# A change to a kernel

A Trainium2 kernel in raw Bass. Each change is traced through the code before it is run; then its result is given, and at the end why.

## The inputs

From the reference program:

~~~python
D_MODEL = 1024
BATCH = 1
SEQ = 1024
DEPTH = 1
D_MIX = D_MODEL
D_HGRN = D_MIX // 2
D_CONV = D_MIX - D_HGRN
HGRN_HEAD_DIM = 128
HGRN_HEADS = D_HGRN // HGRN_HEAD_DIM
CHUNK = 64
CONV_WIDTH = 31
CONV_PAD = CONV_WIDTH // 2
N_IN = 5 * D_HGRN + 2 * D_CONV
PEER_HEADS = 8
PEER_KEYS = 128
PEER_EXPERTS = PEER_KEYS * PEER_KEYS
PEER_TOPK = 16
PEER_DKEY = 256
PEER_HALF = PEER_DKEY // 2
PEER_BLOCK = 128
EPS = 1e-6
kernel_name = 'hgrn2_conformer_peer_hybrid_encoder'
_drawn_inputs = setup_inputs
def setup_inputs(seed: int = 0) -> dict:
    key = jax.random.key(seed)
    ks = jax.random.split(key, 24)
    nrm = jax.random.normal
    f32 = jnp.float32
    Dm = D_MODEL
    return {
        'x': nrm(ks[0], (BATCH, SEQ, Dm), f32),
        'c': nrm(ks[1], (BATCH, Dm), f32),
        'ada_w': nrm(ks[2], (DEPTH, Dm, 6 * Dm), f32) * (0.5 * Dm ** -0.5),
        'ada_b': nrm(ks[3], (DEPTH, 6 * Dm), f32) * 0.02,
        'norm_mix_g': 1.0 + 0.05 * nrm(ks[4], (DEPTH, Dm), f32),
        'w_in': nrm(ks[5], (DEPTH, Dm, N_IN), f32) * Dm ** -0.5,
        'lb_gamma_fwd': 0.1 * nrm(ks[6], (DEPTH + 1, D_HGRN), f32),
        'lb_gamma_bwd': 0.1 * nrm(ks[7], (DEPTH + 1, D_HGRN), f32),
        'hgrn_norm_g': 1.0 + 0.05 * nrm(ks[8], (DEPTH, D_HGRN), f32),
        'conv_w': nrm(ks[9], (DEPTH, CONV_WIDTH, D_CONV), f32) * CONV_WIDTH ** -0.5,
        'conv_b': 0.02 * nrm(ks[10], (DEPTH, D_CONV), f32),
        'conv_ln_g': 1.0 + 0.05 * nrm(ks[11], (DEPTH, D_CONV), f32),
        'conv_ln_b': 0.02 * nrm(ks[12], (DEPTH, D_CONV), f32),
        'w_out': nrm(ks[13], (DEPTH, D_MIX, Dm), f32) * D_MIX ** -0.5,
        'norm_ffn_g': 1.0 + 0.05 * nrm(ks[14], (DEPTH, Dm), f32),
        'peer_wq': nrm(ks[15], (DEPTH, Dm, PEER_HEADS * PEER_DKEY), f32) * Dm ** -0.5,
        'peer_keys1': nrm(ks[16], (DEPTH, PEER_KEYS, PEER_HALF), f32) * PEER_HALF ** -0.5,
        'peer_keys2': nrm(ks[17], (DEPTH, PEER_KEYS, PEER_HALF), f32) * PEER_HALF ** -0.5,
        'peer_u': nrm(ks[18], (DEPTH, PEER_EXPERTS, Dm), f32) * Dm ** -0.5,
        'peer_v': nrm(ks[19], (DEPTH, PEER_EXPERTS, Dm), f32),
        'final_ada_w': nrm(ks[20], (Dm, 2 * Dm), f32) * (0.5 * Dm ** -0.5),
        'final_ada_b': 0.02 * nrm(ks[21], (2 * Dm,), f32),
        'final_norm_g': 1.0 + 0.05 * nrm(ks[22], (Dm,), f32),
    }
def setup_inputs(seed=0):
    import zlib
    import numpy as np
    out = dict(_drawn_inputs(seed))
    spreads = {}
    factors = {'norm_mix_g': 2.798,
     'lb_gamma_fwd': 8.0,
     'lb_gamma_bwd': 8.0,
     'hgrn_norm_g': 3.813,
     'conv_b': 16.163,
     'conv_ln_g': 11.946,
     'conv_ln_b': 29.683,
     'norm_ffn_g': 3.073}
    for name, (base, spread) in spreads.items():
        noise = np.random.default_rng([zlib.crc32(name.encode()), seed]).standard_normal(out[name].shape)
        drawn = base * np.exp(spread * noise) if base else spread * noise
        out[name] = __import__('jax').numpy.asarray(drawn.astype(out[name].dtype))
    for name, factor in factors.items():
        out[name] = (out[name] * factor).astype(out[name].dtype)
    return out
~~~

## The kernel

This version passes the check below. Parts that the changes do not touch are left out, as marked.

~~~python
from contextlib import ExitStack
import numpy as np
import concourse.bass as bass
from concourse import mybir
F32 = mybir.dt.float32
BF16 = mybir.dt.bfloat16
F32R = mybir.dt.float32r
U32 = mybir.dt.uint32
I32 = mybir.dt.int32
ALU = mybir.AluOpType
ACT = mybir.ActivationFunctionType
AX = mybir.AxisListType
P = 128
T = 1024
D = 1024
DC = D // P
HALF = 512
HEADS = 4
CHUNK = 64
# ... lines 20 to 33 left out
NB = T // P
WT = 32
EPS = 1e-6
LOWEST = -3.0e38
COL = {}
# ... lines 39 to 45 left out
KB = 1024
BASE = 16512
R0 = BASE
F0 = BASE + 128 * KB
# ... lines 50 to 53 left out
def two(ap):
    return ap.rearrange("p (h t) -> p h t", h=2)
def rev(ap, back):
    return ap[:, ::-1] if back else ap
def constants(nc, m, io, sem):
    dma = sem("cols_in")
    with nc.Block() as block:
        @block.sync
        def _(sp):
            sp.dma_start(m.cols[:, :], io["cols"]).then_inc(dma, 16)
            sp.dma_start(m.keysT[:, :, :], io["keysT"]).then_inc(dma, 16)
            sp.wait_ge(dma, 32)
# ... lines 66 to 71 stand in the diff
            pool.memset(m.mask[:, :, :], 1)
            pool.drain()
            pool.affine_select(out=m.ident[:, :], in_=m.ident[:, :], compare_op=ALU.not_equal, fill=1.0,
# ... lines 75 to 85 left out
def step1(nc, m, io, sem):
    at = m.at
# ... lines 88 to 90 left out
    sq = at("s1_sq", [P, 2, T], F32, F0 + 32 * KB)
    r = at("s1_r", [P, T], F32, F0 + 48 * KB)
    raw = at("s1_raw", [P, 2, T], F32, F0 + 40 * KB)
    lbt = at("s1_lbt", [P, 8, HEADS], F32, F0 + 61 * KB)
    col = m.col
    ctx = ExitStack()
    with ctx:
        ps_mod = ctx.enter_context(nc.psum_tensor("s1_mod", [P, 2 * DC], F32))
        ps_row = [ctx.enter_context(nc.psum_tensor(f"s1_row{v}", [P, D], F32)) for v in range(2)]
        ps_ss = ctx.enter_context(nc.psum_tensor("s1_ss", [P, T], F32))
        x_in = [sem(f"s1_x_in{k}") for k in range(DC)]
        ada_in = [sem(f"s1_ada_in{k}") for k in range(4)]
        cact_done, sq_ready, sq_used = sem("s1_cact"), sem("s1_sq_r"), sem("s1_sq_u")
        row_ready, row_taken = sem("s1_row_r"), sem("s1_row_t")
        ss_ready, inv_ready, r_ready, mod_ready = sem("s1_ss"), sem("s1_inv"), sem("s1_r_s"), sem("s1_mod_r")
# ... lines 106 to 109 left out
        def _(sp):
            for k in range(DC):
                sp.dma_start(x[:, k, :], io["xT"][k]).then_inc(x_in[k], 16)
            for n in range(4):
                v, ks = n // 2, slice(n % 2 * 4, n % 2 * 4 + 4)
                sp.dma_start(ada[:, v, ks, :], io["ada"][v][:, ks, :]).then_inc(ada_in[n], 16)
            sp.wait_ge(sq_used, DC)
            for n in range(2):
                sp.dma_start(raw[:, n, :], io["w_in"][n].rearrange("p k m -> p (k m)")).then_inc(w_in[n], 16)
        @block.scalar
        def _(act):
            act.activation(m.cact[:, :], col("c"), ACT.Silu).then_inc(cact_done, 1)
            for k in range(DC):
                act.wait_ge(x_in[k], 16)
                if k >= 2:
                    act.wait_ge(sq_used, k - 1)
                act.activation(sq[:, k % 2, :], x[:, k, :], ACT.Square).then_inc(sq_ready, 1)
# ... lines 127 to 129 left out
            act.activation(r[:, :], r[:, :], ACT.Sqrt).then_inc(r_ready, 1)
# ... lines 131 to 147 left out
        def _(pe):
# ... lines 149 to 155 left out
            mm2.then_inc(ss_ready, 1)
# ... lines 157 to 173 left out
        def _(dve):
# ... lines 175 to 182 left out
            dve.wait_ge(ss_ready, 1)
            dve.tensor_scalar(r[:, :], ps_ss[:, :], 1.0 / D, EPS, ALU.mult, ALU.add)
            dve.drain()
            dve.reciprocal(r[:, :], r[:, :]).then_inc(inv_ready, 1)
# ... lines 187 to 203 left out
            dve.scalar_tensor_tensor(m.mods[:, 1, :], m.mods[:, 1, :], 1.0, col("g_mix"), ALU.add, ALU.mult)
            dve.drain()
            def remainder(k):
                dve.wait_ge(hi_ready, k + 1)
                dve.tensor_tensor(m.hn_lo[:, :, k, :], two(x[:, k, :]), m.hn_hi[:, :, k, :].bitcast(F32), ALU.subtract)
            for k in range(DC):
                dve.tensor_scalar(x[:, k, :], x[:, k, :], m.mods[:, 1, k:k + 1],
                                  m.mods[:, 0, k:k + 1], ALU.mult, ALU.add).then_inc(y_ready, 1)
                if k >= 2:
                    remainder(k - 2)
            for k in range(DC - 2, DC):
                remainder(k)
class Weights:
    def __init__(self, m, sem, name, raw_at):
        self.raw = [m.at(f"{name}_raw{s}", [P, DC, P], F32, raw_at + s * 4 * KB) for s in range(2)]
        self.hi, self.lo = m.w_hi, m.w_lo
        self.arrived = [sem(f"{name}_arrived{s}") for s in range(2)]
        self.rounded, self.split, self.used = sem(f"{name}_rounded"), sem(f"{name}_split"), sem(f"{name}_used")
    def begin(self, pe):
        for s in range(2):
            pe.sem_inc(self.arrived[s], 16)
        for count, start in ((self.rounded, 2), (self.split, 4), (self.used, 2)):
            pe.sem_inc(count, start)
    def load(self, sp, pair, s, src):
        sp.wait_ge(self.split, pair * 2 + s + 1)
        sp.dma_start(self.raw[s][:, :, :], src).then_inc(self.arrived[s], 16)
    def round(self, act, pair, s):
        act.wait_ge(self.arrived[s], pair * 16 + 16)
        act.wait_ge(self.used, pair * 2 + s + 1)
        act.activation(self.hi[s][:, :, :], self.raw[s][:, :, :], ACT.Copy).then_inc(self.rounded, 1)
    def remainder(self, pool, pair, s):
        pool.wait_ge(self.rounded, pair * 2 + s + 1)
        pool.tensor_tensor(self.lo[s][:, :, :], self.raw[s][:, :, :], self.hi[s][:, :, :].bitcast(F32),
# ... lines 237 to 251 stand in the diff
    h.low = [m.at(f"head_low{d}", [P, T], F32, F0 + W * d) for d in range(2)]
    h.kk = [m.at(f"head_k{d}", [P, T], F32, F0 + W * (2 + d)) for d in range(2)]
    h.q, h.vT = (m.at(f"head_{n}", [P, T], F32, F0 + W * k) for n, k in (("q", 4), ("vT", 5)))
    return h
def step2(nc, m, io, sem):
    at, col = m.at, m.col
    A_SLOTS, A_PER = 5, 12
    head0 = m.head
    f = F0 + 28 * KB
# ... lines 261 to 265 left out
    e = R0 + 80 * KB
    ada = at("s2_ada", [P, A_SLOTS, D], F32, e)
    vec = at("s2_vec", [P, 6, D], F32, e + 20 * KB)
    sq = [at(f"s2_sq{s}", [P, T], F32, (e + 44 * KB, f + 38 * KB)[s]) for s in range(2)]
    ctx = ExitStack()
    with ctx:
        w = Weights(m, sem, "s2w", f + 30 * KB)
        ps = [ctx.enter_context(nc.psum_tensor(f"s2_ps{s}", [P, T], F32)) for s in range(2)]
        ps_mu = ctx.enter_context(nc.psum_tensor("s2_mu", [P, T], F32))
        ps_var = ctx.enter_context(nc.psum_tensor("s2_var", [P, T], F32))
        sig_ready, glu_done = sem("s2_sig_r"), sem("s2_glu")
        conv_done, mu_ready, d_ready, sq_ready, sq_used = (sem(f"s2_{n}") for n in ("conv", "mu", "d", "sqr", "squ"))
        var_ready, inv_ready, r_ready, xr, stored = (sem(f"s2_{n}") for n in ("var", "inv", "r_s", "xr", "out"))
# ... lines 279 to 281 left out
        evac = sem("s2_evac")
        H0 = 2 * CONV_C
        block = ctx.enter_context(nc.Block())
        @block.sync
        def _(sp):
# ... lines 287 to 289 left out
            def rows(items):
                for n in items:
# ... lines 292 to 294 left out
                    sp.dma_start(ada[:, n % A_SLOTS, :], io["ada"][2 + v][:, k, :]).then_inc(ada_in[n % A_SLOTS], 16)
# ... lines 296 to 303 left out
        def _(act):
            def sigmoid(c):
                act.wait_ge(w.used, c * 2 + 3)
                act.wait_ge(glu_done, c + 1)
                act.activation(sig[:, :], ps[0][:, :], ACT.Sigmoid).then_inc(sig_ready, 1)
            def take(n):
                act.wait_ge(w.used, H0 + n + 3)
# ... lines 311 to 318 left out
                act.drain().then_inc(evac, 1)
            def take_row(v):
                act.wait_ge(row_ready, v + 1)
                act.activation(vec[0:1, v, :], (ps_mu, ps_var)[v % 2][0:1, :], ACT.Copy).then_inc(row_taken, 1)
            act.sem_inc(sig_ready, 1)
# ... lines 324 to 342 left out
            for c in range(CONV_C):
                act.wait_ge(xr, c + 1)
                lg, lb = COL["ln_g"][0] + c, COL["ln_b"][0] + c
                act.activation(acc[:, c, :], acc[:, c, :], ACT.Silu, scale=m.cols[:, lg:lg + 1],
                               bias=m.cols[:, lb:lb + 1])
# ... lines 348 to 356 left out
        def _(pe):
# ... lines 358 to 400 left out
            for c in range(CONV_C):
                pe.wait_ge(sq_ready, c + 1)
# ... lines 403 to 408 left out
        def _(dve):
            dve.sem_inc(glu_done, 1)
# ... lines 411 to 413 left out
            bias = m.cols[:, COL["conv_b"][0]:COL["conv_b"][1]]
            for c in range(CONV_C):
                dve.wait_ge(sig_ready, c + 2)
                dve.wait_ge(w.used, c * 2 + 4)
                dve.tensor_tensor(hp[:, PAD:PAD + T], ps[1][:, :], sig[:, :], ALU.mult).then_inc(glu_done, 1)
# ... lines 419 to 439 left out
            dve.reciprocal(r[:, :], r[:, :]).then_inc(inv_ready, 1)
# ... lines 441 to 443 left out
def step3(nc, m, io, sem):
    at = m.at
    W = 4 * KB
# ... lines 447 to 456 left out
    st = [at(f"s3_st{d}", [P, NB, P], F32, e + 16 * KB + W * d) for d in range(2)]
    kt = [at(f"s3_kt{d}", [P, NB, P], F32, e + 24 * KB + W * d) for d in range(2)]
    sq = at("s3_sq", [P, T], F32, e + 24 * KB)
    r = at("s3_r", [P, T], F32, e + 41 * KB)
    dec = at("s3_dec", [P, 2, NCH], F32, e + 32 * KB)
    g = at("s3_g", [P, T], F32, f[6])
# ... lines 463 to 469 stand in the diff
        k_ready = [sem(f"s3_k_r{d}") for d in range(2)]
        log_ready = [sem(f"s3_log{d}") for d in range(2)]
# ... lines 472 to 476 left out
        q_ready, v_ready, g_ready = sem("s3_q_r"), sem("s3_v_r"), sem("s3_g_r")
        v_turned, vtok_ready = sem("s3_vturn"), sem("s3_vtok_r")
# ... lines 479 to 485 stand in the diff
        def allowed(quad, d):
            t0 = quad // 2 * CHUNK + (quad % 2 * 32 if d == 0 else 0)
            t1 = quad // 2 * CHUNK + (CHUNK if d == 0 else quad % 2 * 32 + 32)
            return slice(32 * quad, 32 * quad + 32), t0, t1
        def place(part, d, odd, i):
            first = odd if d == 0 else 1 - odd
# ... lines 492 to 498 stand in the diff
        def _(sp):
            with sp.Fori(1, NT // 2) as n:
                for s in range(2):
# ... lines 502 to 515 stand in the diff
            pool.drain()
            pool.memset(reset[:, 0::CHUNK], 0.0)
            for d in range(2):
                pool.memset(st[d][:, :, :], 0.0)
                pool.memset(state[d][:, 0, :], 0.0)
            pool.drain().then_inc(const, 1)
# ... lines 522 to 531 stand in the diff
                n = tile_of(kind, h)
                if 0 in ks:
                    w.ready(pe, n // 2, n % 2)
                    if n >= 2:
                        pe.wait_ge(evac, n - 1)
                mm = project(pe, ps[n % 2], w.hi[n % 2], w.lo[n % 2], m.hn_hi, m.hn_lo, ks)
                if DC - 1 in ks:
                    mm.then_inc(w.used, 1)
# ... lines 540 to 542 left out
            def recurrence(h):
                count = [0, 0]
                def batch(i, make):
                    b = i % 2
                    if 9 * h + count[b]:
                        pe.wait_ge(pm_used[b], 9 * h + count[b])
# ... lines 549 to 551 left out
                    mm.then_inc(pm_ready[b], 1)
                pe.wait_ge(v_ready, h + 1)
                if h:
                    pe.wait_ge(o_copied, h)
                    pe.wait_ge(sq_ready, h)
# ... lines 557 to 587 left out
                for b in range(2):
                    pe.wait_ge(pm_used[b], 9 * h + 8)
# ... lines 590 to 597 left out
                mm.then_inc(o_ready, 1)
            def sums(h):
                pe.wait_ge(sq_ready, h + 1)
                for b in range(2):
                    pe.matmul(pm[b][:, :], m.ones[:, :], sq[:, b * HALF:(b + 1) * HALF],
                              start=True, stop=True).then_inc(pm_ready[b], 1)
            w.begin(pe)
            project_tiles(1, "ff", "fb", "q")
            for h in range(HEADS):
                recurrence(h)
                if h + 2 < HEADS:
                    project_tiles(h + 2, "ff")
                    sums(h)
                    project_tiles(h + 2, "fb", "q")
# ... lines 612 to 618 stand in the diff
                if n < NT + 2:
                    w.round(act, n // 2, n % 2)
            def forget(h, d):
                n = tile_of(("ff", "fb")[d], h)
                act.wait_ge(w.used, n + 3)
                if h:
                    act.wait_ge(factors[d], h)
                act.activation(low[d][:, :], ps[n % 2][:, :], ACT.Sigmoid)
                act.activation(kk[d][:, :], ps[n % 2][:, :], ACT.Sigmoid, scale=-1.0)
                act.drain().then_inc(k_ready[d], 1)
                act.sem_inc(evac, 1)
                round_tile(n + 2)
            def query(h):
                n = tile_of("q", h)
                act.wait_ge(w.used, n + 3)
# ... lines 634 to 637 left out
                act.sem_inc(evac, 1)
                round_tile(n + 2)
            def value(h):
                n = tile_of("v", h)
                act.wait_ge(w.used, n + 3)
# ... lines 643 to 646 left out
                act.sem_inc(evac, 1)
                round_tile(n + 2)
            def gate(h):
                n = tile_of("g", h)
                act.wait_ge(w.used, n + 3)
# ... lines 652 to 655 left out
                act.sem_inc(evac, 1)
                round_tile(n + 2)
            def power(h, d):
                act.wait_ge(prep[d], h + 1)
                last = CHUNK - 1 if d == 0 else 0
                act.activation(ku[d][:, :], ku[d][:, :], ACT.Exp).then_inc(ku_power[d], 1)
                act.activation(kr[d][:, :], qr[d][:, :], ACT.Exp, scale=-1.0)
                act.activation(dec[:, d, :], qe[d][:, last::CHUNK], ACT.Exp)
                act.drain()
                act.activation(qr[d][:, :], qr[d][:, :], ACT.Exp)
                act.activation(qe[d][:, :], qe[d][:, :], ACT.Exp)
                act.drain().then_inc(powers[d], 1)
            def root_of(h):
# ... lines 669 to 674 stand in the diff
                                   bias=m.lb[:, d, h:h + 1])
                    act.drain().then_inc(log_ready[d], 1)
            for made in (*k_ready, q_ready, v_ready):
                act.sem_inc(made, 1)
# ... lines 679 to 681 left out
            for h in range(HEADS):
# ... lines 683 to 692 left out
                for d in range(2):
                    for half in range(2):
                        act.wait_ge(pm_ready[half], 9 * h + d + 1)
                        act.activation(kt[d][:, 4 * half:4 * half + 4, :],
                                       pm[half][:, :].rearrange("p (b v) -> p b v", b=4), ACT.Copy)
                        act.drain().then_inc(pm_used[half], 1)
                if h:
                    act.wait_ge(done, h)
                    act.dma_start(m.mix[h - 1], o[:, :]).then_inc(stored, 16)
                if nxt:
                    if h + 2 < HEADS:
                        value(h + 1)
                    logs(h + 1)
                gate(h)
# ... lines 707 to 724 stand in the diff
        @block.vector
        def _(dve):
            chunks = lambda ap: ap.rearrange("p (n c) -> p n c", c=CHUNK)
            def prepare(h):
                for d in range(2):
                    mid, last = (CHUNK // 2 - 1, CHUNK - 1) if d == 0 else (CHUNK // 2, 0)
                    dve.wait_ge(k_ready[d], h + 1)
                    dve.tensor_scalar(kk[d][:, :], kk[d][:, :], m.omlb[:, d, h:h + 1], None, ALU.mult)
                    if h:
                        dve.wait_ge(o_ready, h)
# ... lines 735 to 737 left out
                    dve.tensor_tensor_scan(rev(qe[d][:, :], d), reset[:, :], rev(low[d][:, :], d), 0.0,
                                           ALU.mult, ALU.add)
                    dve.drain()
                    b = chunks(qe[d][:, :])
                    spread = lambda i: b[:, :, i:i + 1].broadcast_to([P, NCH, CHUNK])
                    dve.tensor_tensor(chunks(qr[d][:, :]), b, spread(mid), ALU.subtract)
# ... lines 744 to 752 stand in the diff
                gain = COL["g_hgrn"][0] + h
                dve.scalar_tensor_tensor(o[:, :], o[:, :], m.cols[:, gain:gain + 1], g[:, :], ALU.mult, ALU.mult)
                dve.drain().then_inc(done, 1)
            prepare(0)
            for h in range(HEADS):
# ... lines 758 to 768 left out
                for d in range(2):
                    for half in range(2):
                        dve.wait_ge(pm_ready[half], 9 * h + 3 + d)
# ... lines 772 to 776 left out
                        dve.drain().then_inc(pm_used[half], 1)
                for part in range(4):
                    for odd in range(2):
                        dve.wait_ge(pm_ready[odd], 9 * h + 5 + part)
                    for j in range(4):
                        for d in range(2):
                            n = 4 * part + j
                            c = NCH - 1 - n if d else n
                            if n < NCH - 1:
                                slot = 2 * d + j // 2
                                dve.scalar_tensor_tensor(state[d][:, n + 1, :], state[d][:, n, :], dec[:, d, c:c + 1],
                                                         pm[c % 2][:, slot * P:(slot + 1) * P], ALU.mult, ALU.add)
# ... lines 789 to 794 stand in the diff
                dve.tensor_copy(o[:, :], po[:, :])
# ... lines 796 to 806 stand in the diff
    x = at("s4_x", [P, 2, T], F32, F0 + 40 * KB)
    sq = at("s4_sq", [P, 2, T], F32, F0 + 56 * KB)
    y = at("s4_y", [P, DC, T], F32, R0 + 80 * KB)
    r = at("s4_r", [P, T], F32, F0 + 64 * KB)
# ... lines 811 to 828 stand in the diff
            for k in range(DC):
                sp.wait_ge(h1_ready, k + 1)
                sp.dma_start(m.h1[k], h1[:, k, :]).then_inc(stored, 16)
# ... lines 832 to 845 stand in the diff
                   .then_inc(y_hi, 1)
        @block.gpsimd
# ... lines 848 to 851 left out
        def _(pe):
            def sums(k):
                pe.wait_ge(sq_ready, k + 1)
                for h in range(2):
                    mm = pe.matmul(ps_ss[:, h * HALF:(h + 1) * HALF], m.ones[:, :],
# ... lines 857 to 869 stand in the diff
        def _(dve):
            for k in range(DC):
                dve.wait_ge(w.used, k + 3)
# ... lines 873 to 883 stand in the diff
                                         m.hn_hi[:, :, k, :].bitcast(F32), ALU.add, ALU.subtract)
            for k in range(DC):
                dve.scalar_tensor_tensor(y[:, k, :], h1[:, k, :], m.mods[:, 4, k:k + 1], r[:, :], ALU.mult, ALU.mult)\
                   .then_inc(xn_ready, 1)
                if k >= 2:
# ... lines 889 to 894 stand in the diff
    sc = at("s5_sc", [P, 2, SPARSE, KEYS], F32, F0 + 8 * KB)
    ctx = ExitStack()
    with ctx:
        w = Weights(m, sem, "s5w", F0 + 16 * KB)
        ps = [ctx.enter_context(nc.psum_tensor(f"s5_ps{s}", [P, HALF], F32)) for s in range(2)]
        pk = [ctx.enter_context(nc.psum_tensor(f"s5_pk{s}", [P, HALF], F32)) for s in range(2)]
        q_ready, sc_made, sc_taken = (sem(f"s5_{n}") for n in ("qr", "scm", "sct"))
        stored = [sem(f"s5_stored{s}") for s in range(2)]
        block = ctx.enter_context(nc.Block())
        @block.sync
        def _(sp):
            with sp.Fori(1, PH) as h:
                for s in range(2):
                    w.load(sp, h, s, io["wq"][bass.ds(h * 2 + s, 1)].rearrange("a p k m -> p (a k) m"))
# ... lines 909 to 921 left out
        def _(pe):
            w.begin(pe)
            pe.sem_inc(q_ready, 2)
            with pe.Fori(0, PH) as h:
                for s in range(2):
                    w.ready(pe, h, s)
                    pe.wait_ge(q_ready, h * 2 + s + 1)
                    project(pe, ps[s], w.hi[s], w.lo[s], m.hn_hi, m.hn_lo, halves=(0,)).then_inc(w.used, 1)
# ... lines 930 to 933 left out
        def _(act):
            def query(h, s, again=True):
                act.wait_ge(w.used, h * 2 + s + 3)
                if again:
                    act.wait_ge(sc_made, h * 2 + s - 1)
                act.activation(q[s][:, :], ps[s][:, :], ACT.Copy).then_inc(q_ready, 1)
            def store(h, s):
                act.wait_ge(sc_taken, h * 2 + s + 3)
                act.dma_start(m.scores[0:SPARSE, :, bass.ds(h * 2 + s, 1), :].rearrange("b p c k -> p (b c) k"),
                              sc[:, s, :, :]).then_inc(stored[s], 16)
# ... lines 944 to 960 left out
            for s in range(2):
                act.wait_ge(stored[s], 16 * PH)
# ... lines 963 to 978 left out
class Picks:
    def __init__(self, m, at, s):
        def buffer(name, shape, dt=F32):
            t = m.at(f"pk{s}_{name}", shape, dt, self.end)
            self.end += -(-int(np.prod(shape[1:])) * 4 // 32) * 32
            return t
        self.end = at
        self.val = buffer("val", [P, 2 * PH, TOPK])
        self.key = buffer("key", [P, 2 * PH, TOPK], U32)
        self.rep = [buffer(f"rep{s}", [P, KEYS]) for s in range(2)]
        self.cand = buffer("cand", [P, CANDS])
        self.cand2 = buffer("cand2", [P, CANDS])
        self.best = buffer("best", [P, PH, TOPK])
        self.place = buffer("place", [P, PH, TOPK], U32)
# ... lines 993 to 1009 left out
        at = 0
# ... lines 1011 to 1068 left out
def step6(nc, m, io, sem):
    at = m.at
# ... lines 1071 to 1119 left out
    ctx = ExitStack()
    with ctx:
# ... lines 1122 to 1124 left out
        py = ctx.enter_context(nc.psum_tensor("s6_py", [P, D], F32))
# ... lines 1126 to 1350 left out
        def _(act):
# ... lines 1352 to 1396 left out
            def third_parts(a, r):
# ... lines 1398 to 1402 left out
                for i in range(8):
                    q, t = divmod(i, 2)
                    o = act.activation(hotw[n % 2][2][:, q, :, t], hot1[n % 2][:, q, :, t], ACT.Copy,
                                       scale=rest[:, 1, 8 * r + i:8 * r + i + 1])
# ... lines 1407 to 1648 left out
def step8(nc, m, io, sem):
    at, y = m.at, m.y
    h1 = m.h1_back
    sq = at("s8_sq", [P, 2, T], F32, R0)
    r = at("s8_r", [P, T], F32, R0 + 8 * KB)
    ctx = ExitStack()
    with ctx:
        ps_ss = ctx.enter_context(nc.psum_tensor("s8_ss", [P, T], F32))
        h2_ready, sq_ready, sq_used, ss_ready, inv, root, xn_ready, done, stored = (
            sem(f"s8_{n}") for n in ("h2", "sqr", "squ", "ss", "inv", "root", "xn", "done", "st"))
        block = ctx.enter_context(nc.Block())
        @block.sync
        def _(sp):
            for k in range(DC):
                sp.wait_ge(done, k + 1)
                sp.dma_start(two(io["out"][k]), y[:, :, k, :]).then_inc(stored, 16)
            sp.wait_ge(stored, 16 * DC)
        @block.scalar
        def _(act):
            for k in range(DC):
# ... lines 1669 to 1671 left out
                act.activation(two(sq[:, k % 2, :]), y[:, :, k, :], ACT.Square).then_inc(sq_ready, 1)
            act.wait_ge(inv, 1)
            act.activation(r[:, :], r[:, :], ACT.Sqrt).then_inc(root, 1)
            for k in range(DC):
                act.wait_ge(xn_ready, k + 1)
                act.activation(y[:, :, k, :], y[:, :, k, :], ACT.Identity, scale=m.mods[:, 7, k:k + 1],
                               bias=m.mods[:, 6, k:k + 1]).then_inc(done, 1)
        @block.tensor
        def _(pe):
            for k in range(DC):
                pe.wait_ge(sq_ready, k + 1)
# ... lines 1683 to 1686 left out
            pe.drain().then_inc(ss_ready, 1)
        @block.vector
        def _(dve):
            for k in range(DC):
                dve.scalar_tensor_tensor(y[:, :, k, :], y[:, :, k, :], m.mods[:, 5, k:k + 1], two(h1[:, k, :]), ALU.mult,
                                         ALU.add).then_inc(h2_ready, 1)
            dve.wait_ge(ss_ready, 1)
            dve.tensor_scalar(r[:, :], ps_ss[:, :], 1.0 / D, EPS, ALU.mult, ALU.add)
            dve.drain()
            dve.reciprocal(r[:, :], r[:, :]).then_inc(inv, 1)
            dve.wait_ge(root, 1)
            for k in range(DC):
                dve.tensor_tensor(y[:, :, k, :], y[:, :, k, :], two(r[:, :]), ALU.mult).then_inc(xn_ready, 1)
STEPS = (step1, step2, step3, step4, step5, step6, step8)
def encoder_layer(nc, io, out, steps=7, scratch="Internal"):
    m = Mem()
    m.at = lambda name, shape, dt, off: nc.alloc_sbuf_tensor_at(name, shape, dt, offset=off)
    m.arena = nc.alloc_sbuf_tensor("arena", [P, (C0 + CB - BASE) // 4], F32)
    free = C0
    def constant(name, shape, dt=F32):
        nonlocal free
        t = m.at(name, shape, dt, free)
        free += -(-int(np.prod(shape[1:])) * 4 // 32) * 32
        assert free <= C0 + CB
        return t
    m.cols = constant("cols", [P, NCOL])
    m.ident = constant("ident", [P, P])
    m.ones = constant("ones", [P, P])
    m.iota = constant("iota", [P, KEYS])
    m.mask = constant("mask", [P, 2, P], I32)
    m.keysT = constant("keysT", [P, 2, KEYS])
# ... lines 1718 to 1723 stand in the diff
    m.hn_lo = m.at("hn_lo", [P, 2, DC, HALF], F32R, R0 + 32 * KB)
    m.w_hi = [m.at(f"w_hi{s}", [P, DC, P], F32R, R0 + 64 * KB + s * 8 * KB) for s in range(2)]
    m.w_lo = [m.at(f"w_lo{s}", [P, DC, P], F32R, R0 + 68 * KB + s * 8 * KB) for s in range(2)]
    m.head = head_inputs(m)
    m.picks = [Picks(m, R0 + 104 * KB + 4608 * s, s) for s in range(MADE_PICKS)]
    m.h1_back = m.at("h1_back", [P, DC, T], F32, F0)
    m.y = m.at("y", [P, 2, DC, HALF], F32, R0 + 48 * KB)
    m.col = lambda name: m.cols[:, COL[name][0]:COL[name][1]]
    dram = lambda name, shape: nc.dram_tensor(name, shape, F32, kind=scratch).ap()
    m.mix = dram("s_mix", [2 * HEADS, P, T])
# ... lines 1734 to 1737 left out
    for n, step in enumerate((constants,) + STEPS[:steps]):
        sems = []
        def sem(name):
            sems.append(nc.alloc_semaphore(name))
            return sems[-1]
        step(nc, m, io if n < 7 else {**io, "out": out}, sem)
        nc.clear_and_free_semaphores(sems)
        nc.all_engine_barrier()
def kernel(**inputs):
# ... lines 1747 to 1750 left out
    io = {k: nc.dram_tensor(f"in_{k}", v.shape, mybir.dt.from_np(v.dtype), kind="ExternalInput").ap()
# ... lines 1752 to 1757 left out
def layouts(inputs):
# ... lines 1759 to 1765 left out
    first = {"ff": ff, "fb": fb, "q": q, "v": i, "g": g}
# ... lines 1767 to 1779 left out
        "w_out": tiles(a["w_out"][0]),
# ... lines 1781 to 1788 left out
~~~

## The check

Each version is built for the chip and then run in the instruction-level simulator with its race detector on. The run must end, and the outputs must be finite and agree with the reference within bounds. A version can fail by a data race, a semaphore race, a deadlock, NaN or inf, wrong values, a read of memory that it has not written, or a refusal by the build. The simulator fills memory that was never written with NaN and refuses most reads of bytes that still belong to an earlier tile.

## Change 1, to the kernel above

~~~diff
--- before.py
+++ after.py
@@ -66,6 +66,7 @@
         @block.gpsimd
         def _(pool):
             pool.memset(m.ones[:, :], 1.0)
+            pool.memset(m.eps[:, :], EPS)
             pool.memset(m.ident[:, :], 0.0)
             pool.iota(m.iota[:, :], [[1, KEYS]], base=0, channel_multiplier=0,
                       allow_small_or_imprecise_dtypes=True)
@@ -237,15 +238,15 @@
                            ALU.subtract).then_inc(self.split, 1)
     def ready(self, pe, pair, s):
         pe.wait_ge(self.split, pair * 2 + s + 3)
-def project(pe, out, w_hi, w_lo, x_hi, x_lo, ks=range(DC), halves=range(2)):
+def project(pe, out, w_hi, w_lo, x_hi, x_lo, ks=range(DC), halves=range(2), first=0, last=DC - 1):
     for k in ks:
         for h in halves:
             c = slice(h * HALF, (h + 1) * HALF)
-            pe.matmul(out[:, c], w_hi[:, k, :], x_hi[:, h, k, :], start=(k == 0), stop=False)
+            pe.matmul(out[:, c], w_hi[:, k, :], x_hi[:, h, k, :], start=(k == first), stop=False)
             pe.matmul(out[:, c], w_hi[:, k, :], x_lo[:, h, k, :], start=False, stop=False)
         for h in halves:
             c = slice(h * HALF, (h + 1) * HALF)
-            mm = pe.matmul(out[:, c], w_lo[:, k, :], x_hi[:, h, k, :], start=False, stop=(k == DC - 1))
+            mm = pe.matmul(out[:, c], w_lo[:, k, :], x_hi[:, h, k, :], start=False, stop=(k == last))
     return mm
 def head_inputs(m):
     h, W = Mem(), 4 * KB
@@ -463,7 +464,8 @@
     ctx = ExitStack()
     with ctx:
         w = Weights(m, sem, "s3w", e + 33 * KB)
-        ps = [ctx.enter_context(nc.psum_tensor(f"s3_ps{s}", [P, T], F32)) for s in range(2)]
+        m.hold = ExitStack()
+        ps = m.ps = [m.hold.enter_context(nc.psum_tensor(f"s3_ps{s}", [P, T], F32)) for s in range(2)]
         po = ctx.enter_context(nc.psum_tensor("s3_po", [P, T], F32))
         pm = [ctx.enter_context(nc.psum_tensor(f"s3_pm{s}", [P, HALF], F32)) for s in range(2)]
         const, evac = sem("s3_const"), sem("s3_evac")
@@ -479,7 +481,9 @@
         pm_ready = [sem(f"s3_pm_r{s}") for s in range(2)]
         pm_used = [sem(f"s3_pm_u{s}") for s in range(2)]
         o_ready, o_copied, sq_ready = sem("s3_o_r"), sem("s3_o_c"), sem("s3_sq_r")
-        mix_hi, mix_lo = sem("s3_mix_hi"), sem("s3_mix_lo")
+        mix_hi, lo_pool, lo_dve, mixed = sem("s3_mix_hi"), sem("s3_lo_pool"), sem("s3_lo_dve"), sem("s3_mixed")
+        mix_in = [sem(f"s3_mix_in{i}") for i in range(2 * HEADS - 1)]
+        next_in = sem("s3_next_in")
         inv, root, done, stored = sem("s3_inv"), sem("s3_root"), sem("s3_done"), sem("s3_stored")
         block = ctx.enter_context(nc.Block())
         W0, NT = 2 * CONV_C + MADE, len(HEAD_TILES) - MADE
@@ -492,7 +496,9 @@
             n = 4 * part + 2 * i + first
             return n, (NCH - 1 - n if d else n)
         FROM_DRAM = [HEADS + c for c in range(CONV_C)] + list(range(HEADS - 1))
-        raw = [x[:, :, :].rearrange("p k m -> p (k m)") for x in w.raw]
+        raw = [at(f"s3_mix{i}", [P, T], F32, f[n]) for i, n in enumerate((0, 1, 2, 3, 4, 5, 9))]
+        next_w = [at(f"s3_next_w{i}", [P, DC, P], F32, f[12 + i]) for i in range(2)]
+        next_x = [at(f"s3_next_x{i}", [P, T], F32, f[10 + i]) for i in range(2)]
         def tile_of(kind, h):
             return HEAD_TILES.index((kind, h)) - MADE
         @block.sync
@@ -502,14 +508,17 @@
                     w.load(sp, n, s, io["w_in"][bass.ds(n * 2 + W0 + s, 1)].rearrange("a p k m -> p (a k) m"))
             for s in range(2):
                 w.load(sp, NT // 2, s, io["w_out"][s])
+            for b in range(2):
+                sp.wait_ge(pm_ready[b], 9 * (HEADS - 1) + 4)
             for i, k in enumerate(FROM_DRAM):
-                if i < 2:
-                    sp.wait_ge(w.split, NT + i + 3)
-                else:
-                    sp.wait_ge(mix_lo, i - 1)
                 if k < HEADS:
                     sp.wait_ge(stored, 16 * (k + 1))
-                sp.dma_start(raw[i % 2], m.mix[k]).then_inc(w.arrived[i % 2], 16)
+                sp.dma_start(raw[i][:, :], m.mix[k]).then_inc(mix_in[i], 16)
+            sp.wait_ge(o_ready, HEADS)
+            for i in range(2):
+                sp.dma_start(next_x[i][:, :], io["xT"][i]).then_inc(next_in, 16)
+                sp.dma_start(next_w[i][:, :, :], io["w_out"][2 + i]).then_inc(next_in, 16)
+            sp.wait_ge(next_in, 64)
         @block.gpsimd
         def _(pool):
             pool.memset(reset[:, :], 1.0)
@@ -522,10 +531,11 @@
             with pool.Fori(1, NT // 2 + 1) as n:
                 for s in range(2):
                     w.remainder(pool, n, s)
-            for i, k in enumerate(FROM_DRAM + [HEADS - 1]):
-                pool.wait_ge(mix_hi, i + 1)
-                pool.tensor_tensor(m.hn_lo[:, :, k, :], two(raw[i % 2] if i < len(FROM_DRAM) else o[:, :]),
-                                   m.hn_hi[:, :, k, :].bitcast(F32), ALU.subtract).then_inc(mix_lo, 1)
+            for i, k in enumerate(FROM_DRAM):
+                if i % 2 == 0:
+                    pool.wait_ge(mix_hi, i + 1)
+                    pool.tensor_tensor(m.hn_lo[:, :, k, :], two(raw[i][:, :]), m.hn_hi[:, :, k, :].bitcast(F32),
+                                       ALU.subtract).then_inc(lo_pool, 1)
         @block.tensor
         def _(pe):
             def project_part(kind, h, ks):
@@ -612,7 +622,26 @@
                 else:
                     if h + 2 == HEADS:
                         project_tiles(h + 1, "v")
-                    sums(h)
+                        sums(h)
+            def mix_part(k):
+                for n in range(2):
+                    mm = project(pe, ps[n], w.hi[n], w.lo[n], m.hn_hi, m.hn_lo, (k,), first=FROM_DRAM[0], last=HEADS - 1)
+                return mm
+            for n in range(2):
+                w.ready(pe, NT // 2, n)
+            pe.wait_ge(evac, NT)
+            for i, k in enumerate(FROM_DRAM):
+                if i % 2 == 0:
+                    pe.wait_ge(lo_pool, i // 2 + 1)
+                else:
+                    pe.wait_ge(lo_dve, i // 2 + 1)
+                mix_part(k)
+                if i == 0:
+                    sums(HEADS - 1)
+            pe.wait_ge(lo_dve, len(FROM_DRAM) // 2 + 1)
+            mix_part(HEADS - 1)
+            pe.drain().then_inc(mixed, 1)
+            pe.wait_ge(mixed, 1)
         @block.scalar
         def _(act):
             def round_tile(n):
@@ -669,6 +698,16 @@
                 act.wait_ge(inv, h + 1)
                 act.activation(r[:, :], r[:, :], ACT.Sqrt)
                 act.drain().then_inc(root, 1)
+            def last_root():
+                for b in range(2):
+                    act.wait_ge(pm_ready[b], 9 * HEADS)
+                    act.activation(r[:, b * HALF:(b + 1) * HALF], pm[b][:, :], ACT.Sqrt, scale=1.0 / P,
+                                   bias=m.eps[:, 0:1])
+                act.drain().then_inc(root, 1)
+            def square_of(h):
+                act.wait_ge(o_copied, h + 1)
+                act.activation(sq[:, :], o[:, :], ACT.Square)
+                act.drain().then_inc(sq_ready, 1)
             def logs(h):
                 for d in range(2):
                     act.activation(low[d][:, :], low[d][:, :], ACT.Ln, scale=m.omlb[:, d, h:h + 1],
@@ -707,18 +746,16 @@
                 if not nxt:
                     act.wait_ge(w.used, NT + 2)
                     for i, k in enumerate(FROM_DRAM):
-                        act.wait_ge(w.arrived[i % 2], 16 * (NT // 2 + i // 2 + 2))
-                        act.activation(m.hn_hi[:, :, k, :], two(raw[i % 2]), ACT.Copy).then_inc(mix_hi, 1)
-                act.wait_ge(o_copied, h + 1)
-                act.activation(sq[:, :], o[:, :], ACT.Square)
-                act.drain().then_inc(sq_ready, 1)
+                        act.wait_ge(mix_in[i], 16)
+                        act.activation(m.hn_hi[:, :, k, :], two(raw[i][:, :]), ACT.Copy).then_inc(mix_hi, 1)
+                square_of(h)
                 if nxt:
                     power(h + 1, 0)
                     if h + 2 == HEADS:
                         value(h + 1)
                 if nxt:
                     power(h + 1, 1)
-            root_of(HEADS - 1)
+            last_root()
             act.wait_ge(done, HEADS)
             act.activation(m.hn_hi[:, :, HEADS - 1, :], two(o[:, :]), ACT.Copy).then_inc(mix_hi, 1)
             act.wait_ge(stored, 16 * (HEADS - 1))
@@ -744,9 +781,14 @@
                     dve.tensor_tensor(chunks(ku[d][:, :]), spread(last), b, ALU.subtract)
                     dve.drain().then_inc(prep[d], 1)
             def finish(h):
-                dve.reciprocal(r[:, :], r[:, :])
-                dve.drain().then_inc(inv, 1)
-                dve.wait_ge(root, h + 1)
+                if h + 1 < HEADS:
+                    dve.reciprocal(r[:, :], r[:, :])
+                    dve.drain().then_inc(inv, 1)
+                    dve.wait_ge(root, h + 1)
+                else:
+                    dve.wait_ge(root, h + 1)
+                    dve.reciprocal(r[:, :], r[:, :])
+                    dve.drain()
                 dve.wait_ge(g_ready, h + 1)
                 dve.tensor_tensor(o[:, :], o[:, :], r[:, :], ALU.mult)
                 dve.drain()
@@ -789,6 +831,12 @@
                         dve.drain()
                     for odd in range(2):
                         dve.drain().then_inc(pm_used[odd], 1)
+                if h + 1 == HEADS:
+                    for i, k in enumerate(FROM_DRAM):
+                        if i % 2:
+                            dve.wait_ge(mix_hi, i + 1)
+                            dve.tensor_tensor(m.hn_lo[:, :, k, :], two(raw[i][:, :]), m.hn_hi[:, :, k, :].bitcast(F32),
+                                              ALU.subtract).then_inc(lo_dve, 1)
                 dve.wait_ge(o_ready, h + 1)
                 if h:
                     dve.wait_ge(stored, 16 * h)
@@ -796,11 +844,14 @@
                 dve.drain().then_inc(o_copied, 1)
                 if h + 1 < HEADS:
                     prepare(h + 1)
-                for b in range(2):
-                    dve.wait_ge(pm_ready[b], 9 * h + 9)
-                    dve.tensor_scalar(r[:, b * HALF:(b + 1) * HALF], pm[b][:, :], 1.0 / P, EPS, ALU.mult, ALU.add)
-                    dve.drain().then_inc(pm_used[b], 1)
+                    for b in range(2):
+                        dve.wait_ge(pm_ready[b], 9 * h + 9)
+                        dve.tensor_scalar(r[:, b * HALF:(b + 1) * HALF], pm[b][:, :], 1.0 / P, EPS, ALU.mult, ALU.add)
+                        dve.drain().then_inc(pm_used[b], 1)
             finish(HEADS - 1)
+            dve.wait_ge(mix_hi, len(FROM_DRAM) + 1)
+            dve.tensor_tensor(m.hn_lo[:, :, HEADS - 1, :], two(o[:, :]), m.hn_hi[:, :, HEADS - 1, :].bitcast(F32),
+                              ALU.subtract).then_inc(lo_dve, 1)
 def step4(nc, m, io, sem):
     at = m.at
     h1 = at("s4_h1", [P, DC, T], F32, F0)
@@ -811,18 +862,18 @@
     ctx = ExitStack()
     with ctx:
         w = Weights(m, sem, "s4w", F0 + 48 * KB)
-        ps = [ctx.enter_context(nc.psum_tensor(f"s4_ps{s}", [P, T], F32)) for s in range(2)]
+        ps = m.ps
         ps_ss = ctx.enter_context(nc.psum_tensor("s4_ss", [P, T], F32))
         x_in = [sem(f"s4_x_in{s}") for s in range(2)]
         h1_ready, sq_ready, sq_used = (sem(f"s4_{n}") for n in ("h1r", "sqr", "squ"))
-        ss_ready, inv, root, xn_ready, y_hi, stored = (sem(f"s4_{n}") for n in ("ss", "inv", "root", "xn", "yhi", "st"))
+        ss_ready, root, xn_ready, y_hi, stored = (sem(f"s4_{n}") for n in ("ss", "root", "xn", "yhi", "st"))
         block = ctx.enter_context(nc.Block())
         @block.sync
         def _(sp):
-            for k in range(DC):
-                if k >= 2:
+            for k in range(2, DC):
+                if k >= 4:
                     w.load(sp, k // 2, k % 2, io["w_out"][k])
-                    sp.wait_ge(h1_ready, k - 1)
+                sp.wait_ge(h1_ready, k - 1)
                 sp.dma_start(x[:, k % 2, :], io["xT"][k]).then_inc(x_in[k % 2], 16)
             for s in range(2):
                 w.load(sp, DC // 2, s, io["wq"][s])
@@ -832,14 +883,17 @@
             sp.wait_ge(stored, 16 * DC)
         @block.scalar
         def _(act):
+            w.round(act, 1, 0)
+            w.round(act, 1, 1)
             for k in range(DC):
-                w.round(act, (k + 2) // 2, k % 2)
+                if k >= 2:
+                    w.round(act, (k + 2) // 2, k % 2)
                 act.wait_ge(h1_ready, k + 1)
                 if k >= 2:
                     act.wait_ge(sq_used, k - 1)
                 act.activation(sq[:, k % 2, :], h1[:, k, :], ACT.Square).then_inc(sq_ready, 1)
-            act.wait_ge(inv, 1)
-            act.activation(r[:, :], r[:, :], ACT.Sqrt).then_inc(root, 1)
+            act.wait_ge(ss_ready, 1)
+            act.activation(r[:, :], ps_ss[:, :], ACT.Sqrt, scale=1.0 / D, bias=m.eps[:, 0:1]).then_inc(root, 1)
             for k in range(DC):
                 act.wait_ge(xn_ready, k + 1)
                 act.activation(m.hn_hi[:, :, k, :], two(y[:, k, :]), ACT.Identity, bias=m.mods[:, 3, k:k + 1])\
@@ -857,13 +911,17 @@
                                    sq[:, k % 2, h * HALF:(h + 1) * HALF], start=(k == 0), stop=(k == DC - 1))
                 mm.then_inc(sq_used, 1)
             w.begin(pe)
-            for k in range(DC):
+            pe.sem_inc(w.used, 2)
+            for s in range(2):
+                pe.sem_inc(w.arrived[s], 16)
+                pe.sem_inc(x_in[s], 16)
+            for k in range(2, DC):
                 w.ready(pe, k // 2, k % 2)
-                if k >= 2:
-                    pe.wait_ge(h1_ready, k - 1)
+                pe.wait_ge(h1_ready, k - 1)
                 project(pe, ps[k % 2], w.hi[k % 2], w.lo[k % 2], m.hn_hi, m.hn_lo).then_inc(w.used, 1)
-                if k:
-                    sums(k - 1)
+                if k == 2:
+                    sums(0)
+                sums(k - 1)
             sums(DC - 1)
             pe.drain().then_inc(ss_ready, 1)
         @block.vector
@@ -873,11 +931,9 @@
                 dve.wait_ge(x_in[k % 2], 16 * (k // 2 + 1))
                 dve.scalar_tensor_tensor(h1[:, k, :], ps[k % 2][:, :], m.mods[:, 2, k:k + 1], x[:, k % 2, :],
                                          ALU.mult, ALU.add).then_inc(h1_ready, 1)
-            dve.wait_ge(ss_ready, 1)
-            dve.tensor_scalar(r[:, :], ps_ss[:, :], 1.0 / D, EPS, ALU.mult, ALU.add)
+            dve.wait_ge(root, 1)
+            dve.reciprocal(r[:, :], r[:, :])
             dve.drain()
-            dve.reciprocal(r[:, :], r[:, :]).then_inc(inv, 1)
-            dve.wait_ge(root, 1)
             def remainder(k):
                 dve.wait_ge(y_hi, k + 1)
                 dve.scalar_tensor_tensor(m.hn_lo[:, :, k, :], two(y[:, k, :]), m.mods[:, 3, k:k + 1],
@@ -889,6 +945,7 @@
                     remainder(k - 2)
             for k in range(DC - 2, DC):
                 remainder(k)
+    m.hold.close()
 def step5(nc, m, io, sem):
     at = m.at
     q = [at(f"s5_q{s}", [P, HALF], F32, F0 + s * 4 * KB) for s in range(2)]
@@ -1718,6 +1775,7 @@
     m.mods = constant("mods", [P, 8, DC])
     m.cact = constant("cact", [P, DC])
     m.turn = constant("turn", [P, P], F32R)
+    m.eps = constant("eps", [P, 1])
     m.lb = constant("lb", [P, 2, HEADS])
     m.omlb = constant("omlb", [P, 2, HEADS])
     m.hn_hi = m.at("hn_hi", [P, 2, DC, HALF], F32R, R0)
~~~

### Trace

1. The diff in order.
   - constants: `m.eps` is filled with EPS.
   - `project`: new `first`, `last`, defaulting to 0 and 7.
   - step3 PSUM: `ps` moves to `m.hold`, also named `m.ps`.
   - step3 semaphores: `mix_lo` becomes `lo_pool` and `lo_dve`; `mixed`, seven `mix_in` and `next_in` are new.
   - step3 buffers: seven `raw` tiles at f[0..5], f[9]; `next_x` at f[10], f[11]; `next_w` at f[12], f[13].
   - step3 SP: mix loads follow `pm_ready`, next loads follow `o_ready`.
   - step3 Pool: even remainders. PE: the first two w_out tiles are accumulated into `ps`. ACT: `last_root`, `square_of`. DVE: odd remainders and a new last `finish`.
   - step4: starts at k=2 with counts advanced, `inv` removed, root read from PSUM; `m.hold.close()` at the end.
   - setup: `m.eps`, [P, 1], 32 bytes of the constant area.

2. Who writes `m.eps`? `pool.memset(m.eps[:, :], EPS)` runs in `constants`, and `nc.all_engine_barrier()` separates it from step3 and step4. `bias=m.eps[:, 0:1]` is a per-partition fp32 pointer operand, which ACTIVATE takes. The growth is 32 bytes; C0 and CB are not printed.

3. PSUM lifetime. In step3 `ps` is entered before `po` and `pm`, so ctx frees `pm` and `po` while `ps` stays. Step4 then holds four banks of `ps` and two of `ps_ss`, six of eight; ctx frees `ps_ss` first, then `m.hold.close()`. The order is last in, first out.

4. Accumulation flags. FROM_DRAM = [4,5,6,7,0,1,2], and the last part is k=3. `first=4` starts each half, and each half of a [P, 1024] fp32 tile is its own bank, so no start clears the other half. Only k=3 has stop. Sums between parts go to `pm`, other banks. The `w_lo` matmul of k=4 follows the start in the same half. The sum is complete: eight k for each n.

5. Are `ps` and the weights free before `mix_part(4)`? `pe.wait_ge(evac, NT)` needs every tile evacuated. `w.ready(pe, NT // 2, n)` waits split >= NT+3 and NT+4; begin gives 4 and Pool's pairs 1..NT/2 give NT more, so NT+4 arrives. These slots hold `io["w_out"][s]`, matching n = 0, 1.

6. Part counts. Even i = 0,2,4,6 lift `lo_pool` to 4; PE waits 1,2,3,4. Odd i = 1,3,5 lift `lo_dve` to 3; PE waits 1,2,3. After `finish(3)` DVE waits mix_hi >= 8, met by seven conversions plus k=3, and lifts `lo_dve` to 4; PE waits 7//2+1 = 4. Each semaphore has one incrementing engine. Each remainder waits on `mix_hi`, so it follows the conversion, and thereby the load `mix_in[i]` >= 16.

7. Can `hn_hi` or `hn_lo` be overwritten under a projection? ACT waits `w.used` >= NT+2, all projections plus begin's 2, before its first conversion. Remainders come later through `mix_hi`. This closes at that wait.

8. Does the last head deadlock? SP waits for both `pm_ready` >= 31, four batches into head 3; ACT's kt copies (28, 29) precede its conversions, and DVE's st work at 30, 31 needs no conversion. Loads release ACT. DVE, after the states, waits mix_hi 2, 4, 6, which ACT supplies without DVE. It then copies `o` and lifts `o_copied` to 4. ACT squares, `sq_ready` becomes 4, and PE, having done part i=0, runs `sums(3)`, lifting `pm_ready` to 36. `last_root` waits exactly 9*4 = 36. No cycle appears.

9. `sums` indentation: h=0,1 take the upper branch; h=2 runs it under `h + 2 == HEADS`; h=3 takes it only after part 0. One per head. At h=3 DVE drops its `pm_used` increments at the end; PE has no batch after `sums(3)` to wait for them.

10. The new root. Three `root_of` calls and `last_root` give root 4; `finish(3)` waits root >= 4. `inv` reaches 3 and is awaited up to 3. DVE's reciprocal of `r` follows ACT's drain, and its own drain precedes the multiply. ACT's overwrite of `r` follows DVE's head-2 use, because ACT waited `done` >= 3 in head 3. Sqrt followed by reciprocal is the same quantity, 1/sqrt(mean + eps).

11. Do the new tiles land on live bytes? `head_inputs` places low, kk, q, vT at F0 + 0..20 KB, in 4 KB pieces, which match f[0..5] if f steps by W from F0; `g` is f[6], untouched. Those are inputs to the factors, transposes and scores, and SP waits until both pm banks show four batches of head 3. `st`, `kt`, `r`, `dec` lie in e. The f list, the tenants of f[7..14] and the DVE lines that multiply by q and kk are left out, so that part cannot be closed on printed lines. f[10..13] get their loads after `o_ready` >= 4, after PE's last output matmul of the recurrence.

12. Do the handed-over tiles match step4? With f[n] = F0 + 4n KB, f[10] and f[11] are F0+40 and +44 KB, exactly s4_x; f[12], f[13] are +48, +52 KB, exactly s4w raw. Shapes agree. SP waits `next_in` >= 64, all four DMAs in full, before the step ends. The `stored` waits 16, 32, 48 each name a unique earlier DMA, since DVE waits `stored` before reusing `o`.

13. Step4 counts. PE: used = 2+2 = 4, arrived = 32 per slot, x_in = 16 per slot, rounded 2, split 4. `round(1,0)` needs arrived 32 and used 3; `round(1,1)` used 4. Remainder pair 1 needs rounded 3, 4 and makes split 5, 6 (its loop lines are left out, but old step4 rounded the same pairs 1 to 4). PE k=2 needs split 5. DVE k=0,1 wait used 3, 4 and x_in 16, all present. Loads for k=4 wait split 5; `round(2,0)` waits arrived 48 and used 5, met by project k=2. At k=7 project lifts used to 10, which DVE's k+3 = 10 matches.

14. Could a DMA meet an early x_in or arrived wait? The k=2 x load waits h1_ready >= 1, after DVE passed x_in[0] >= 16; the k=3 load waits 2. The first weight load waits split >= 5, after `round(1,0)` passed arrived 32. Each wait has one source.

15. Step4 ordering. Project k=2 waits h1_ready >= 1, so ps[0] is read; k=3 waits 2. PE then runs sums 0 and 1 at k=2, 2 at k=3, up to 6 at k=7, then 7. ACT squares 0 and 1 before `round(2,0)`, so sums(1) at k=2 gets sq_ready 2. The k=2 square waits sq_used 1, from sums(0). No cycle.

16. Step4 tail. `ss_ready` follows a PE drain; ACT writes `r`, DVE waits root, takes the reciprocal and drains before use. The five names of the semaphore unpacking match five strings.

17. PE ends step3 with a drain into `mixed` and a wait on it, then the barrier, so DVE's read of `m.ps` in step4 is ordered. The riskiest access is the mix load into f[0..5] and f[9], held by `sp.wait_ge(pm_ready[b], 9 * (HEADS - 1) + 4)`; a race there is possible only through omitted lines. All printed counts, lifetimes and addresses agree, so a pass is forecast.

Verdict before the run: it passes the check (chance of passing: 77 in 100).

### Result

The version read memory that it had not written, or went out of bounds.

~~~text
RuntimeError: Attempt to read data for sbuf tensor s4w_raw0_4553 (id: 106) accessed memory that's potentially conflicting with
  - s3_next_w0_1850 (line 1760, 
~~~

## Trying a fix

The message refuses a read through s4w_raw0 because its bytes potentially conflict with s3_next_w0; it is cut inside the second tensor's entry. The change loads `io["w_out"][2 + i]` into `next_w` in step3. In step4 SP first loads pair 2, so `w.round(act, 1, 0)` reads pair 1 through a new `Weights` tensor that no step4 instruction has written. Equal addresses do not transfer ownership between tensor handles. The same slip stands at `next_x`: DVE at k=0 and k=1 reads `s4_x`, while step3 filled s3_next_x0 and s3_next_x1. A repair that keeps the early loads must carry the handles that were written into step4, as `m.ps` already is. Passing both lists on keeps the early loads; it also needs no guess that f[10] and f[11] are adjacent.

~~~diff
--- before.py
+++ after.py
@@ -498,6 +498,6 @@
         FROM_DRAM = [HEADS + c for c in range(CONV_C)] + list(range(HEADS - 1))
         raw = [at(f"s3_mix{i}", [P, T], F32, f[n]) for i, n in enumerate((0, 1, 2, 3, 4, 5, 9))]
-        next_w = [at(f"s3_next_w{i}", [P, DC, P], F32, f[12 + i]) for i in range(2)]
-        next_x = [at(f"s3_next_x{i}", [P, T], F32, f[10 + i]) for i in range(2)]
+        next_w = m.next_w = [at(f"s3_next_w{i}", [P, DC, P], F32, f[12 + i]) for i in range(2)]
+        next_x = m.next_x = [at(f"s3_next_x{i}", [P, T], F32, f[10 + i]) for i in range(2)]
         def tile_of(kind, h):
             return HEAD_TILES.index((kind, h)) - MADE
@@ -856,5 +856,5 @@
     at = m.at
     h1 = at("s4_h1", [P, DC, T], F32, F0)
-    x = at("s4_x", [P, 2, T], F32, F0 + 40 * KB)
+    x = m.next_x
     sq = at("s4_sq", [P, 2, T], F32, F0 + 56 * KB)
     y = at("s4_y", [P, DC, T], F32, R0 + 80 * KB)
@@ -863,4 +863,5 @@
     with ctx:
         w = Weights(m, sem, "s4w", F0 + 48 * KB)
+        w.raw = m.next_w
         ps = m.ps
         ps_ss = ctx.enter_context(nc.psum_tensor("s4_ss", [P, T], F32))
@@ -875,5 +876,5 @@
                     w.load(sp, k // 2, k % 2, io["w_out"][k])
                 sp.wait_ge(h1_ready, k - 1)
-                sp.dma_start(x[:, k % 2, :], io["xT"][k]).then_inc(x_in[k % 2], 16)
+                sp.dma_start(x[k % 2][:, :], io["xT"][k]).then_inc(x_in[k % 2], 16)
             for s in range(2):
                 w.load(sp, DC // 2, s, io["wq"][s])
@@ -930,5 +931,5 @@
                 dve.wait_ge(w.used, k + 3)
                 dve.wait_ge(x_in[k % 2], 16 * (k // 2 + 1))
-                dve.scalar_tensor_tensor(h1[:, k, :], ps[k % 2][:, :], m.mods[:, 2, k:k + 1], x[:, k % 2, :],
+                dve.scalar_tensor_tensor(h1[:, k, :], ps[k % 2][:, :], m.mods[:, 2, k:k + 1], x[k % 2][:, :],
                                          ALU.mult, ALU.add).then_inc(h1_ready, 1)
             dve.wait_ge(root, 1)
~~~

Step4 now reads both weight slots and both x slots through the tensors that step3's DMAs wrote, and later loads reuse the same handles. Shapes and semaphore counts stay as traced; the tensors s4w_raw0 and s4w_raw1 are placed but never accessed. The f list is left out: if f[10..13] are not F0+40 to F0+52 KB, a step4 tile may overlap a carried one. A later race or value error may also have been hidden, but the printed counts agree. Chance of passing: 82 in 100.

The patched version passed the check.

The pass confirms that step 4 may read the carried handles. The program likely does the same as before, so the patch mainly quiets the check; the patched version was not run on a chip. It gives up no early load and adds no wait. The hunks for `next_x` and `next_w` were not run apart. The unused `s4w_raw` pair is still allocated. That the addresses equal the old ones rests on the left-out `f` list.

## Why change 1 failed

The rule comes from the check: most reads, through another tensor, of bytes that still belong to an earlier tile are refused. Before the change, step 4 loaded `s4_x` and its own `w.raw` itself before reading them. The first two `w_out` tiles were loaded in step 3 through that step's `w.raw` and rounded there into the shared `m.w_hi`.

A chip would likely be unharmed if `f` is spaced as step 12 assumed: step 3 waits `next_in` at 64, the Trainium skill's page on DMA says a full count means landed data, and a barrier follows.

The trace in hindsight. Step 12 went wrong. It found that "f[10] and f[11] are F0+40 and +44 KB, exactly s4_x; f[12], f[13] are +48, +52 KB, exactly s4w raw" and took equal addresses and shapes as a handover. It never asked under which tensor name the bytes were written. Its "Shapes agree" holds for the weights, and for x slot by slot: `next_x` was two `[P, T]` tensors, while `s4_x` is one `[P, 2, T]` tensor; the patched version therefore indexes `x[k % 2]`. The printed kernel shows the accepted form: `m.head = head_inputs(m)` carries tensor handles between steps, and this change does the same for PSUM with `m.ps`.

Step 12 gave its addresses under the stated condition "With f[n] = F0 + 4n KB", which no printed line shows. Step 13 counted the pre-advanced `arrived` and `x_in` values correctly, but relied on step 12 for the claim that the step 3 loads replace the skipped ones. Step 17 then named the mix loads as the riskiest access, which the message does not concern, and its "All printed counts, lifetimes and addresses agree" passed over the change of tensor.

To carry over. When a load moves into an earlier step and the later step's semaphores are advanced to skip its own load, check that the reader uses the very tensor handle the load wrote, or a view of it. Matching address and shape do not satisfy this checker.
